# Issue point of the expert-weight prefetch inside the MoE product loop, relative to the split of the current weight tile

A Trainium2 kernel in Tile, reviewed for correctness before it was run.

## The reference

~~~python
import jax, jax.numpy as jnp
from jax import lax
import numpy as np
D_MODEL = 1024
BATCH = 1
SEQ = 512
DEPTH = 2
CTX_LEN = 256
GRID_W = 64
EPS = 1e-6
F_GROUPS = 4
F_GROUP_DIM = D_MODEL // 16
F_WIDTH = F_GROUPS * F_GROUP_DIM
M_HEADS = 4
M_HEAD_DIM = D_MODEL // 16
M_WIDTH = M_HEADS * M_HEAD_DIM
M_CONV_W = 3
M_CHUNK = 128
M_GATES = 2 * 2 * M_HEADS
A_HEADS = 8
A_NOPE = D_MODEL // 16
A_ROPE = D_MODEL // 32
A_V = D_MODEL // 16
A_WIDTH = A_HEADS * A_V
Q_LORA = 3 * D_MODEL // 8
KV_LORA = D_MODEL // 4
ROPE_BASE = 10000.0
Q_BLOCK = 128
D_MIX = F_WIDTH + M_WIDTH + A_WIDTH
IN_SIZES = (F_WIDTH, 2 * M_WIDTH, M_WIDTH, M_WIDTH, M_GATES, Q_LORA, KV_LORA, A_ROPE)
IN_COLS = sum(IN_SIZES)
N_EXPERTS = 16
EC_FACTOR = 2
EXPERT_FF = D_MODEL
kernel_name = "hybrid_fnet_mlstm_mla_ec_diffusion"
def rms_norm(x, g):
    xf = x.astype(jnp.float32)
    y = xf * lax.rsqrt(jnp.mean(xf * xf, -1, keepdims=True) + EPS)
    return (y * g.astype(jnp.float32)).astype(x.dtype)
def modulated_rms(x, g, shift, scale):
    return rms_norm(x, g) * (1 + scale) + shift
def split_in(u):
    outs = []
    start = 0
    for size in IN_SIZES:
        outs.append(u[..., start:start + size])
        start += size
    return outs
def axial_rope(n, dtype):
    rows = n // GRID_W
    row_id = jnp.repeat(jnp.arange(rows, dtype=jnp.float32), GRID_W)
    col_id = jnp.tile(jnp.arange(GRID_W, dtype=jnp.float32), rows)
    n_freq = A_ROPE // 4
    inv = ROPE_BASE ** (-jnp.arange(n_freq, dtype=jnp.float32) / n_freq)
    ang = jnp.concatenate([row_id[:, None] * inv, col_id[:, None] * inv], -1)
    return jnp.cos(ang).astype(dtype), jnp.sin(ang).astype(dtype)
def apply_rope(t, cos, sin):
    half = A_ROPE // 2
    t1, t2 = t[..., :half], t[..., half:]
    cs, sn = cos[:, None, :], sin[:, None, :]
    return jnp.concatenate([t1 * cs - t2 * sn, t1 * sn + t2 * cs], -1)
def fourier_mix(u):
    b, t, _ = u.shape
    ug = u.astype(jnp.float32).reshape(b, t, F_GROUPS, F_GROUP_DIM)
    y = jnp.fft.fft2(ug, axes=(1, 3), norm="ortho").real
    return y.reshape(b, t, F_WIDTH).astype(u.dtype)
def centred_dwconv(u, w, bias):
    pad = (M_CONV_W - 1) // 2
    y = lax.conv_general_dilated(u, w[:, None, :], window_strides=(1,), padding=[(pad, pad)],
                                 dimension_numbers=("NWC", "WIO", "NWC"), feature_group_count=u.shape[-1])
    return y + bias
def mlstm_prepare(qk, v, gates, conv_w, conv_b, ib, fb):
    b, t, _ = v.shape
    qk = jax.nn.silu(centred_dwconv(qk, conv_w, conv_b))
    q, k = qk[..., :M_WIDTH], qk[..., M_WIDTH:]
    heads = lambda a: a.reshape(b, t, M_HEADS, M_HEAD_DIM).transpose(0, 2, 1, 3)
    g = gates.astype(jnp.float32).reshape(b, t, 2, 2, M_HEADS)
    logi = (g[:, :, :, 0] + ib.astype(jnp.float32)).transpose(2, 0, 3, 1)
    logf = jax.nn.log_sigmoid(g[:, :, :, 1] + fb.astype(jnp.float32)).transpose(2, 0, 3, 1)
    return heads(q) * (M_HEAD_DIM ** -0.5), heads(k), heads(v), logi, logf
def mlstm_scan(q, k, v, logi, logf, state):
    b, h, t, d = q.shape
    nc = t // M_CHUNK
    to_chunks = lambda a: jnp.moveaxis(a.astype(jnp.float32).reshape(b, h, nc, M_CHUNK, *a.shape[3:]), 2, 0)
    xs = (to_chunks(q), to_chunks(k), to_chunks(v), to_chunks(logi), to_chunks(logf))
    tri = jnp.tril(jnp.ones((M_CHUNK, M_CHUNK), bool))
    def step(carry, inp):
        C, n, m = carry
        qc, kc, vc, ic, fc = inp
        bcum = jnp.cumsum(fc, -1)
        dmat = bcum[..., :, None] - bcum[..., None, :] + ic[..., None, :]
        dmat = jnp.where(tri, dmat, -jnp.inf)
        inter = bcum + m[..., None]
        m_t = jnp.maximum(inter, dmat.max(-1))
        w = jnp.exp(dmat - m_t[..., None])
        a = jnp.exp(inter - m_t)
        s = jnp.einsum("bhtd,bhsd->bhts", qc, kc) * w
        num = a[..., None] * jnp.einsum("bhtd,bhde->bhte", qc, C) + jnp.einsum("bhts,bhse->bhte", s, vc)
        den = a * jnp.einsum("bhtd,bhd->bht", qc, n) + s.sum(-1)
        h_out = num / jnp.maximum(jnp.abs(den), jnp.exp(-m_t))[..., None]
        btot = bcum[..., -1]
        dec = btot[..., None] - bcum + ic
        m_new = jnp.maximum(btot + m, dec.max(-1))
        ws = jnp.exp(dec - m_new[..., None])
        a_st = jnp.exp(btot + m - m_new)
        C_new = a_st[..., None, None] * C + jnp.einsum("bhs,bhsd,bhse->bhde", ws, kc, vc)
        n_new = a_st[..., None] * n + jnp.einsum("bhs,bhsd->bhd", ws, kc)
        return (C_new, n_new, m_new), h_out
    state, hs = lax.scan(step, state, xs)
    return state, jnp.moveaxis(hs, 0, 2).reshape(b, h, t, d)
def mlstm_bidirectional(ctx_m, lat_m):
    qc, kc, vc, ic, fc = ctx_m
    qx, kx, vx, ix, fx = lat_m
    b = qx.shape[0]
    zero = (jnp.zeros((b, M_HEADS, M_HEAD_DIM, M_HEAD_DIM), jnp.float32),
            jnp.zeros((b, M_HEADS, M_HEAD_DIM), jnp.float32),
            jnp.zeros((b, M_HEADS), jnp.float32))
    rev = lambda a: jnp.flip(a, axis=2)
    st_f, hc_f = mlstm_scan(qc, kc, vc, ic[0], fc[0], zero)
    _, hx_f = mlstm_scan(qx, kx, vx, ix[0], fx[0], st_f)
    st_b, hc_b = mlstm_scan(rev(qc), rev(kc), rev(vc), rev(ic[1]), rev(fc[1]), zero)
    _, hx_b = mlstm_scan(rev(qx), rev(kx), rev(vx), rev(ix[1]), rev(fx[1]), st_b)
    return hx_f + rev(hx_b), hc_f + rev(hc_b)
def mlstm_output(h, o, g):
    b, _, t, _ = h.shape
    hn = h * lax.rsqrt(jnp.mean(h * h, -1, keepdims=True) + EPS)
    hn = hn.transpose(0, 2, 1, 3).reshape(b, t, M_WIDTH) * g.astype(jnp.float32)
    return hn.astype(o.dtype) * jax.nn.sigmoid(o)
def mla_project(cq, ckv, kr, qn_g, wq_up, kvn_g, wkv_up, rope):
    b, t, _ = cq.shape
    q = (rms_norm(cq, qn_g) @ wq_up).reshape(b, t, A_HEADS, A_NOPE + A_ROPE)
    kv = (rms_norm(ckv, kvn_g) @ wkv_up).reshape(b, t, A_HEADS, A_NOPE + A_V)
    q_nope, q_rope = q[..., :A_NOPE], q[..., A_NOPE:]
    k_nope, v = kv[..., :A_NOPE], kv[..., A_NOPE:]
    k_rope = kr[:, :, None, :]
    if rope is not None:
        q_rope = apply_rope(q_rope, *rope)
        k_rope = apply_rope(k_rope, *rope)
    q = jnp.concatenate([q_nope, q_rope], -1)
    k = jnp.concatenate([k_nope, jnp.broadcast_to(k_rope, (b, t, A_HEADS, A_ROPE))], -1)
    return q, k, v
def block_attention(q, k, v):
    b, tq, h, dk = q.shape
    nb = tq // Q_BLOCK
    qb = jnp.moveaxis(q.reshape(b, nb, Q_BLOCK, h, dk), 1, 0)
    scale = dk ** -0.5
    def one(qi):
        s = jnp.einsum("bqhd,bkhd->bhqk", qi, k).astype(jnp.float32) * scale
        p = jax.nn.softmax(s, -1).astype(v.dtype)
        return jnp.einsum("bhqk,bkhd->bqhd", p, v)
    out = lax.map(one, qb)
    return jnp.moveaxis(out, 0, 1).reshape(b, tq, h * v.shape[-1])
def expert_choice_moe(h, router_w, w_gate, w_up, w_down):
    b, n, _ = h.shape
    cap = EC_FACTOR * n // N_EXPERTS
    aff = jax.nn.softmax((h @ router_w).astype(jnp.float32), -1)
    g, idx = lax.top_k(jnp.swapaxes(aff, 1, 2), cap)
    xe = jax.vmap(lambda hb, ib: hb[ib])(h, idx)
    hid = jax.nn.silu(jnp.einsum("becd,edf->becf", xe, w_gate)) * jnp.einsum("becd,edf->becf", xe, w_up)
    ye = jnp.einsum("becf,efd->becd", hid, w_down) * g[..., None].astype(h.dtype)
    bidx = jnp.arange(b)[:, None, None]
    return jnp.zeros_like(h).at[bidx, idx].add(ye)
def setup_inputs(seed: int = 0) -> dict:
    key = jax.random.key(seed)
    ks = jax.random.split(key, 24)
    nrm = lambda k, shape, s: jax.random.normal(k, shape, jnp.float32) * s
    L, D = DEPTH, D_MODEL
    return {
        "x": nrm(ks[0], (BATCH, SEQ, D), 1.0),
        "c": nrm(ks[1], (BATCH, D), 1.0),
        "ctx": nrm(ks[2], (BATCH, CTX_LEN, D), 1.0),
        "c_ctx": nrm(ks[3], (D,), 1.0),
        "ada_w": nrm(ks[4], (L, D, 6 * D), 0.5 * D ** -0.5),
        "ada_b": nrm(ks[5], (L, 6 * D), 0.01),
        "norm1_g": 1.0 + nrm(ks[6], (L, D), 0.05),
        "norm2_g": 1.0 + nrm(ks[7], (L, D), 0.05),
        "w_in": nrm(ks[8], (L, D, IN_COLS), D ** -0.5),
        "m_conv_w": nrm(ks[9], (L, M_CONV_W, 2 * M_WIDTH), M_CONV_W ** -0.5),
        "m_conv_b": nrm(ks[10], (L, 2 * M_WIDTH), 0.01),
        "m_ib": nrm(ks[11], (L, 2, M_HEADS), 0.1),
        "m_fb": 3.0 + nrm(ks[12], (L, 2, M_HEADS), 0.5),
        "m_norm_g": 1.0 + nrm(ks[13], (L, M_WIDTH), 0.05),
        "a_qnorm_g": 1.0 + nrm(ks[14], (L, Q_LORA), 0.05),
        "a_wq_up": nrm(ks[15], (L, Q_LORA, A_HEADS * (A_NOPE + A_ROPE)), Q_LORA ** -0.5),
        "a_kvnorm_g": 1.0 + nrm(ks[16], (L, KV_LORA), 0.05),
        "a_wkv_up": nrm(ks[17], (L, KV_LORA, A_HEADS * (A_NOPE + A_V)), KV_LORA ** -0.5),
        "w_out": nrm(ks[18], (L, D_MIX, D), D_MIX ** -0.5),
        "router_w": nrm(ks[19], (L, D, N_EXPERTS), D ** -0.5),
        "e_w_gate": nrm(ks[20], (L, N_EXPERTS, D, EXPERT_FF), D ** -0.5),
        "e_w_up": nrm(ks[21], (L, N_EXPERTS, D, EXPERT_FF), D ** -0.5),
        "e_w_down": nrm(ks[22], (L, N_EXPERTS, EXPERT_FF, D), EXPERT_FF ** -0.5),
        "final_g": 1.0 + nrm(ks[23], (D,), 0.05),
    }
def reference(x, c, ctx, c_ctx, ada_w, ada_b, norm1_g, norm2_g, w_in, m_conv_w, m_conv_b, m_ib, m_fb,
              m_norm_g, a_qnorm_g, a_wq_up, a_kvnorm_g, a_wkv_up, w_out, router_w, e_w_gate, e_w_up,
              e_w_down, final_g):
    b, n, _ = x.shape
    rope = axial_rope(n, x.dtype)
    for layer in range(DEPTH):
        with_ctx_out = layer < DEPTH - 1
        mod_x = (jax.nn.silu(c) @ ada_w[layer] + ada_b[layer])[:, None, :]
        mod_c = (jax.nn.silu(c_ctx) @ ada_w[layer] + ada_b[layer])[None, None, :]
        sh1x, sc1x, g1x, sh2x, sc2x, g2x = jnp.split(mod_x, 6, -1)
        sh1c, sc1c, g1c, sh2c, sc2c, g2c = jnp.split(mod_c, 6, -1)
        ux = modulated_rms(x, norm1_g[layer], sh1x, sc1x) @ w_in[layer]
        uc = modulated_rms(ctx, norm1_g[layer], sh1c, sc1c) @ w_in[layer]
        fx, qkx, vx, ox, gx, cqx, ckvx, krx = split_in(ux)
        fc, qkc, vc, oc, gc, cqc, ckvc, krc = split_in(uc)
        ya_x = fourier_mix(fx)
        lat_m = mlstm_prepare(qkx, vx, gx, m_conv_w[layer], m_conv_b[layer], m_ib[layer], m_fb[layer])
        ctx_m = mlstm_prepare(qkc, vc, gc, m_conv_w[layer], m_conv_b[layer], m_ib[layer], m_fb[layer])
        hb_x, hb_c = mlstm_bidirectional(ctx_m, lat_m)
        yb_x = mlstm_output(hb_x, ox, m_norm_g[layer])
        q_x, k_x, v_x = mla_project(cqx, ckvx, krx, a_qnorm_g[layer], a_wq_up[layer], a_kvnorm_g[layer], a_wkv_up[layer], rope)
        q_c, k_c, v_c = mla_project(cqc, ckvc, krc, a_qnorm_g[layer], a_wq_up[layer], a_kvnorm_g[layer], a_wkv_up[layer], None)
        yc_x = block_attention(q_x, jnp.concatenate([k_x, k_c], 1), jnp.concatenate([v_x, v_c], 1))
        x = x + g1x * (jnp.concatenate([ya_x, yb_x, yc_x], -1) @ w_out[layer])
        if with_ctx_out:
            ya_c = fourier_mix(fc)
            yb_c = mlstm_output(hb_c, oc, m_norm_g[layer])
            yc_c = block_attention(q_c, k_c, v_c)
            ctx = ctx + g1c * (jnp.concatenate([ya_c, yb_c, yc_c], -1) @ w_out[layer])
        hx = modulated_rms(x, norm2_g[layer], sh2x, sc2x)
        x = x + g2x * expert_choice_moe(hx, router_w[layer], e_w_gate[layer], e_w_up[layer], e_w_down[layer])
        if with_ctx_out:
            hc = modulated_rms(ctx, norm2_g[layer], sh2c, sc2c)
            ctx = ctx + g2c * expert_choice_moe(hc, router_w[layer], e_w_gate[layer], e_w_up[layer], e_w_down[layer])
    return rms_norm(x, final_g)
_drawn_inputs = setup_inputs
def setup_inputs(seed=0):
    import zlib
    import numpy as np
    out = dict(_drawn_inputs(seed))
    spreads = {}
    factors = {'ctx': 3.354,
     'ada_b': 5.25,
     'norm1_g': 4.107,
     'norm2_g': 3.535,
     'm_conv_b': 8.0,
     'm_ib': 8.0,
     'm_norm_g': 7.721,
     'a_qnorm_g': 8.0,
     'a_kvnorm_g': 8.0}
    for name, (base, spread) in spreads.items():
        noise = np.random.default_rng([zlib.crc32(name.encode()), seed]).standard_normal(out[name].shape)
        drawn = base * np.exp(spread * noise) if base else spread * noise
        out[name] = __import__('jax').numpy.asarray(drawn.astype(out[name].dtype))
    for name, factor in factors.items():
        out[name] = (out[name] * factor).astype(out[name].dtype)
    return out
~~~

## The kernel before

This version gave wrong values:

~~~text
output 0 (1, 512, 1024): relative error 9.471e-01 (under 2e-2 is asked for); farthest at (0, 69, 643): -7.1988205909729 for 4.014830112457275
~~~

Parts that the change does not touch are left out, as marked.

~~~python
import math
from contextlib import ExitStack
import numpy as np
import concourse.bass as bass
import concourse.tile as tile
from concourse import mybir
F = mybir.dt.float32
R = mybir.dt.float32r
U32 = mybir.dt.uint32
AF = mybir.ActivationFunctionType
OP = mybir.AluOpType
AX = mybir.AxisListType
L = 2
D = 1024
TX = 512
TC = 256
T = TX + TC
NT = T // 128
KD = D // 128
NE = 16
CAPX = 64
CAPC = 32
CAP = CAPX + CAPC
SEGS = ((0, TX), (TX, TC))
EPS = 1e-6
BIG = 1e30
ACTS = "natural_log_exp_and_others"
V_ADAB, V_N1, V_N2, V_CW, V_CB, V_QN, V_KVN, V_MN = 0, 48, 56, 64, 76, 80, 83, 85
V_IB, V_FB, V_LAYER = 87, 88, 89
V_FG = L * V_LAYER
V_C = V_FG + 8
NV = V_C + 16
MT_MISC, MT_QK, MT_CKV, MT_CQ, MT_O = 0, 1, 5, 7, 10
NMT = 12
# ... lines 35 to 91 left out
def _constants():
# ... lines 93 to 124 left out
    colid = np.tile(np.arange(64, dtype=f32), 8)
# ... lines 126 to 168 left out
def weave(a, b, rate):
# ... lines 170 to 175 left out
    while not all(done):
        if not done[0]:
            step(0, a)
        due = rate + due if not done[0] else 1
        while due >= 1 and not done[1]:
            step(1, b)
            due -= 1
RATE = 0.6
VEARLY = 1
XB = 2
AHEAD = 2
HALVES = (slice(0, 512), slice(512, 1024))
# ... lines 188 to 192 left out
class _Kernel:
    def __init__(self, es, tc, io, out, dbg=None):
# ... lines 195 to 199 left out
        self.ps = es.enter_context(tc.tile_pool(name="ps", bufs=2, space=bass.MemoryType.PSUM))
        self.dram = es.enter_context(tc.tile_pool(name="dram", bufs=1, space=bass.MemoryType.DRAM))
        nc.scalar.preload_act_table_set(ACTS)
        self.ring = self.pool("ring", 1)
        self.arr = sb.tile([128, 4, 1024], F, name="arr")
        self.narr = 0
        self.XT = {}
        self.vec = sb.tile([128, NV], F, name="vec")
        nc.sync.dma_start(self.vec, io["vec"])
        self.ident = sb.tile([128, 128], F, name="ident")
        nc.sync.dma_start(self.ident, io["ident"])
        self.sel = sb.tile([128, 728], F, name="sel")
        nc.sync.dma_start(self.sel, io["sel"])
        self.iota = sb.tile([128, 512], F, name="iota")
        self.ones = sb.tile([128, 128], F, name="ones")
        nc.vector.memset(self.ones, 1.0)
        self.first = sb.tile([128, 4], F, name="first")
# ... lines 217 to 219 left out
        self.mod = [[sb.tile([128, 2, 2], F, name=f"mod{l}_{j}") for j in range(24)] for l in range(L)]
        self.cs = sb.tile([128, KD, 32], F, name="cs")
        self.fillers = []
        self.sq = {}
    def pool(self, name, bufs, **kw):
        return self.es.enter_context(self.tc.tile_pool(name=name, bufs=bufs, **kw))
    def big(self):
        return self.ps.tile([128, 1024], F, name="big", tag="big", bufs=3)
    def small(self):
        return self.ps.tile([128, 512], F, name="sm", tag="sm", bufs=2)
# ... lines 230 to 260 left out
    def place(self, i, dt=F):
        return self.sb.tile([128, XB, T], dt, name=f"X{i}", tag=f"X{i}", bufs=1)
# ... lines 263 to 267 left out
    def scratch(self):
        self.nscr += 1
        return self.ring.tile([128, 1024], R, name="scr", tag=("wH", "wL")[self.nscr % 2], bufs=2)[:, 0:T].bitcast(F)
    def slot(self, dt=F, name="s3"):
        return self.s3.tile([128, T], dt, name=name, tag="s3", bufs=self.nslot)
    def square(self, m, x, w, scratch, eng=None):
# ... lines 274 to 277 left out
        s = self.sq.get(w.start, []) if m else []
        if len(s) > 1:
            eng.tensor_tensor(out=s[0][:, w], in0=s[0][:, w], in1=s[1][:, w], op=OP.add)
        self.sq[w.start] = s[0:1] + [sq]
    def rstd_cols(self, nt, dim):
# ... lines 283 to 290 left out
        c = self.sb.tile([128, 3, NT], F, name="rc", tag="rc", bufs=2)
# ... lines 292 to 295 left out
    def rstd_rows(self, nt, dim):
# ... lines 297 to 300 left out
        for a, b in zip(ends, ends[1:]):
            sums = self.sq.pop(a)
            for g in range(4):
                lo, hi = max(a, g * n), min(b, g * n + n)
                for i, x in enumerate(sums if lo < hi else ()):
                    self.mm(ps[32 * g:32 * g + 32, lo - g * n:hi - g * n], self.ones[:, 0:32], x[:, lo:hi], i == 0, i == len(sums) - 1)
        c = self.sb.tile([128, 3, 32 * NT], F, name="rr", tag="rr", bufs=1)
        v, u, r = (c[:, i, 0:n] for i in range(3))
# ... lines 309 to 327 left out
    def split(self, raw, eng=None, pool=None):
        n = raw.shape[1]
        h, lo = ((pool or self.ring).tile([128, 1024], R, name=t, tag=t, bufs=2) for t in ("wH", "wL"))
# ... lines 331 to 356 left out
    def ada(self, l, j, pool=None):
        nc = self.nc
        src = self.io["ada"][l, j]
        if pool:
            raw = pool.tile([128, 2048], F, name="raw", tag="raw", bufs=4)
# ... lines 362 to 370 left out
        row = self.sb.tile([128, 256], F, name="arow", tag="arow", bufs=2)
# ... lines 372 to 387 left out
    def attention(self, l):
# ... lines 389 to 395 left out
        with ExitStack() as es:
            P = lambda name, bufs=1, **kw: es.enter_context(tc.tile_pool(name=f"{name}{l}", bufs=bufs, **kw))
# ... lines 398 to 404 left out
            else:
                home = self.dram.tile([KD, 128, T], F, name=f"home{l}")
# ... lines 407 to 443 left out
            with tc.tile_pool(name=f"ada{l}", bufs=1, side="right") as ap:
# ... lines 445 to 456 left out
            mp = esr.enter_context(tc.tile_pool(name=f"mp{l}", bufs=1, side="right"))
            masks = mp.tile([128, 2, 128], F, name="masks")
# ... lines 459 to 498 left out
            va = mp.tile([128, NT, 4, 65], F, name="va")
# ... lines 500 to 542 left out
            self.mla(l, y, segs, w, nt, home)
            while self.fillers and self.fillers[0].layer == l:
                self.fill()
            P = lambda name: self.em.enter_context(tc.tile_pool(name=f"{name}{l}", bufs=1, side="right"))
            self.er, self.mo = P("er"), P("mo")
            self.npre = self.nsplit = 0
            self.route_begin(l, segs)
            self.xg = []
            def done(m):
                self.square(m, self.XT[m], w, self.slot)
                self.route_block(l, m, segs)
            self.out_proj(l, y, segs, lambda: [self.prefetch(l) for _ in range(6)], done)
            self.route_end(l, segs)
    def out_proj(self, l, y, segs, loaded, done):
# ... lines 557 to 568 left out
    def mlstm_rows(self, l, mp, gi, gf):
# ... lines 570 to 581 left out
        M = rw("M")
        m = mp.tile([40, 8], F, name="m")
# ... lines 584 to 589 left out
        G = [self.slot(name=f"G{d}") for d in range(2)]
# ... lines 591 to 603 left out
        Md = self.dram.tile([8, T], F, name=f"Md{l}")
# ... lines 605 to 620 left out
        ar = mp.tile([40, 8], F, name="ar")
# ... lines 622 to 626 left out
        ast = mp.tile([128, 4, 8], F, name="ast")
        nc.vector.tensor_copy(ast[:, :, 0:NT], ps[:, 0:32].rearrange("p (a b) -> p a b", b=8)[:, :, 0:NT])
        GT = mp.tile([128, NT, 2, 4, 4], F, name="GT")
# ... lines 630 to 637 left out
    def mlstm(self, l, mp, qk, va, masks, nt):
# ... lines 639 to 642 left out
        C = mp.tile([128, 2, NT, 2, 130], F, name="C")
        nc.gpsimd.memset(C.rearrange("p a b c d -> p (a b c d)"), 0.0)
        for j in range(NT - 1):
            for d in range(2):
                t = order[d][j]
                kw = mp.tile([128, 4, 64], F, name="kw", tag="kw", bufs=3)
# ... lines 649 to 664 left out
        for t in range(nt):
            sl = slice(t * 128, (t + 1) * 128)
            S = self.big()
# ... lines 668 to 671 left out
            for d in range(2):
                j = order[d].index(t)
                mb = mp.tile([128, 4, 128], F, name="mb", tag="mb", bufs=2)
# ... lines 675 to 677 left out
                E = mp.tile([128, 512], F, name="E", tag="E", bufs=2)
# ... lines 679 to 689 left out
                nm = mp.tile([128, 4, 65], F, name="nm", tag="nm", bufs=2)
                nc.vector.tensor_tensor(out=nm, in0=v4(ps[:, 512:772]), in1=col(t, d, 1).unsqueeze(2).to_broadcast([128, 4, 65]), op=OP.mult)
                nc.vector.tensor_tensor(out=nm, in0=nm, in1=v4(ps[:, 0:260]), op=OP.add)
                dn = mp.tile([128, 4], F, name="dn", tag="dn", bufs=2)
# ... lines 694 to 704 left out
    def mlstm_end(self, l, mp, so, y, nt, w):
        nc, hs = self.nc, self.hs
        ss = mp.tile([128, 3, NT * 4], F, name="ss")
        for t in range(nt):
            sq = mp.tile([128, 4, 64], F, name="sq", tag="kw", bufs=3)
# ... lines 710 to 808 left out
    def mla(self, l, y, segs, w, nt, home):
# ... lines 810 to 812 left out
        with tc.tile_pool(name=f"ma{l}", bufs=1, side="right") as wp:
            rope = wp.tile([128, 2, T], F, name="rope")
# ... lines 815 to 846 left out
            def scores(hd, blk, i):
# ... lines 848 to 855 left out
                st = wp.tile([128, 4], F, name="st", tag="st", bufs=8)
# ... lines 857 to 863 left out
            def turn(hd, blk, i, pr):
                k0, _ = keys(blk)
                kn = (T - k0) // 128
                if i == 0:
                    pts[hd, blk] = [wp.tile([128, 6, 256], R, name="pt", tag="pt", bufs=4) for _ in range(2)]
# ... lines 869 to 876 left out
            def values(hd, blk):
# ... lines 878 to 886 left out
                hv = wp.tile([64, 256], F, name="hv", tag="hv", bufs=2)
# ... lines 888 to 890 left out
            LAG = 5
            probs = {}
            prep(0)
            for n in range(len(units) + LAG + 1):
                if n < len(units):
                    u = units[n]
                    probs[n] = scores(*u)
                    if u[1:] == (0, 1) and u[0] < 7:
                        prep(u[0] + 1)
                m = n - LAG
                if 0 <= m < len(units):
                    turn(*units[m], probs.pop(m))
                m = n - LAG - 1
                if 0 <= m < len(units) and units[m][2] == 1:
                    values(*units[m][:2])
                    if units[m][1] == nt // 2 - 1:
# ... lines 907 to 913 left out
    def route_begin(self, l, segs):
        nc, mo = self.nc, self.mo
        wr = self.slot(name="wr")[:, 0:KD * NE].rearrange("p (k e) -> p k e", k=KD)
        nc.sync.dma_start(wr.rearrange("p k e -> p (k e)"), self.io["wr"][:, l * KD * NE:(l + 1) * KD * NE])
        ws = self.slot(name="ws")[:, 0:256].rearrange("p (k s e) -> p k s e", k=KD, s=2)
        wg = self.slot(name="wg")[:, 0:512].rearrange("p (k s e) -> p k s e", k=KD, s=2)
        nc.gpsimd.memset(wg, 0.0)
        for p in range(KD // 2):
            for s in range(len(segs)):
                q = slice(2 * p, 2 * p + 2)
                for o, j in ((ws[:, q, s, :], 12), (wg[:, q, s, 0:NE], 16)):
                    nc.vector.tensor_tensor(out=o, in0=wr[:, q, :], in1=self.mod[l][j + p][:, :, s:s + 1].to_broadcast([128, 2, NE]), op=OP.mult)
        self.wg, self.lsh = wg, []
        for s in range(len(segs)):
            ps = self.small()
            for k in range(KD):
                self.mm(ps[:, 0:NE], self.ones, ws[:, k, s, :], k == 0, k == KD - 1)
            self.lsh.append(mo.tile([128, NE], F, name=f"lsh{s}"))
            self.copy(self.lsh[s], ps[:, 0:NE])
        self.hsh = []
        for s in range(len(segs)):
            for i in range(2):
                ps = self.small()
                for k in range(4):
                    d = self.slot(name="dg")[:, 0:128]
                    nc.gpsimd.tensor_scalar(d, self.ident, self.md(l, 24 + 4 * i + k, s), 1.0, op0=OP.mult, op1=OP.mult)
                    self.mm(ps[:, k * 128:(k + 1) * 128], self.ones, d, True, True)
                self.hsh.append(self.slot(name="hsh")[:, 0:512])
                self.copy(self.hsh[-1], ps)
    def route_block(self, l, m, segs):
        x = self.slot(name="xg")
        for s, (a, n) in enumerate(segs):
            self.nc.scalar.activation(x[:, a:a + n], self.XT[m][:, a:a + n], AF.Copy, scale=self.md(l, 32 + m, s))
        self.xg.append(x)
        if m % 4 == 3:
            if m == 3:
                self.lps = self.big()
            for g in range(4):
                k = m - 3 + g
                for s, (a, n) in enumerate(segs):
                    self.mm(self.lps[32 * g:32 * g + 32, a:a + n], self.wg[:, k, s, :], self.XT[k][:, a:a + n], m == 3, m == KD - 1)
    def route_end(self, l, segs):
        nc, mo = self.nc, self.mo
        ctxout = len(segs) > 1
        nt = (segs[-1][0] + segs[-1][1]) // 128
        w = slice(0, 128 * nt)
        lg = self.slot(name="lg")
        self.copy(lg[:, w], self.lps[:, w])
        r = self.rstd_cols(nt, D)
        ps = self.small()
        for t in range(nt):
            self.mm(ps[:, t * NE:(t + 1) * NE], lg[:, t * 128:(t + 1) * 128], self.sel[:, 8:24], True, True)
        lv = ps[:, 0:nt * NE].rearrange("p (t e) -> p t e", e=NE)
        sm = mo.tile([128, 3, NT], F, name="sm")
        af = mo.tile([128, NT, NE], F, name="af")
        bc = lambda x: x.unsqueeze(2).to_broadcast([128, nt, NE])
        nc.vector.tensor_tensor(out=af[:, 0:nt], in0=lv, in1=bc(r), op=OP.mult)
        for s, (a, n) in enumerate(segs):
            t = slice(a // 128, (a + n) // 128)
            nc.vector.tensor_tensor(out=af[:, t], in0=af[:, t], in1=self.lsh[s].unsqueeze(1).to_broadcast([128, n // 128, NE]), op=OP.add)
        nc.vector.tensor_reduce(out=sm[:, 0, 0:nt], in_=af[:, 0:nt], axis=AX.X, op=OP.max)
        nc.vector.tensor_tensor(out=af[:, 0:nt], in0=af[:, 0:nt], in1=bc(sm[:, 0, 0:nt]), op=OP.subtract)
        nc.scalar.activation(af[:, 0:nt], af[:, 0:nt], AF.Exp)
        nc.vector.tensor_reduce(out=sm[:, 1, 0:nt], in_=af[:, 0:nt], axis=AX.X, op=OP.add)
        nc.vector.reciprocal(sm[:, 2, 0:nt], sm[:, 1, 0:nt])
        afp = mo.tile([128, 2, 96], F, name="afp")
        nc.gpsimd.memset(afp, -1.0)
        for u in range(2):
            av = afp[:, u, 0:16 * nt].rearrange("p (q e) -> p q e", e=32)[:, :, 0:NE]
            nc.vector.tensor_tensor(out=av, in0=af[:, u:nt:2], in1=sm[:, 2, u:nt:2].unsqueeze(2).to_broadcast([128, nt // 2, NE]), op=OP.mult)
        ps = self.small()
        for u in range(2):
            self.tr(ps[0:96, u * 128:(u + 1) * 128], afp[:, u, :])
        A = self.slot(name="A")[0:96, 0:256]
        nc.vector.tensor_copy(A, ps[0:96, 0:256])
        self.hd = self.dram.tile([nt * 128, D], F, name=f"hd{l}")
        for t in range(nt):
            ps = self.big()
            sl = slice(t * 128, (t + 1) * 128)
            for k in range(KD):
                self.tr(ps[:, k * 128:(k + 1) * 128], self.xg[k][:, sl])
            for i in range(2):
                h = self.slot(name="ht")[:, 0:512]
                sh, p = self.hsh[(0 if t < TX // 128 else 2) + i], ps[:, 512 * i:512 * i + 512]
                if t == 0:
                    nc.vector.scalar_tensor_tensor(h, p, r[:, t:t + 1], sh, op0=OP.mult, op1=OP.add)
                else:
                    nc.scalar.activation(h, p, AF.Copy, scale=r[:, t:t + 1])
                    nc.gpsimd.tensor_tensor(out=h, in0=h, in1=sh, op=OP.add)
                nc.sync.dma_start(self.hd[sl, 512 * i:512 * i + 512], h)
        val = mo.tile([96, CAPX], F, name="val")
        idx = mo.tile([96, CAPX], U32, name="idx")
        for j in range(CAPX // 8):
            c = slice(8 * j, 8 * j + 8)
            nc.vector.max(out=val[:, c], in_=A)
            nc.vector.max_index(out=idx[:, c], in_max=val[:, c], in_values=A)
            if j < CAPX // 8 - 1:
                nc.vector.match_replace(out=A, in_to_replace=val[:, c], in_values=A, imm_value=-1.0)
        fx = mo.tile([96, CAPX], F, name="fx")
        nc.vector.tensor_copy(fx, idx)
        mv = mo.tile([NE, 4, CAPX], F, name="mv")
        nc.vector.tensor_copy(mv[:, 0, :], val[32:48, :][:, ::-1])
        nc.vector.tensor_scalar(mv[:, 1, :], fx[32:48, :][:, ::-1], 256.0, None, op0=OP.add)
        nc.vector.tensor_tensor(out=mv[:, 2, :], in0=val[0:16, :], in1=mv[:, 0, :], op=OP.is_ge)
        nc.vector.tensor_tensor(out=mv[:, 3, :], in0=fx[0:16, :], in1=mv[:, 1, :], op=OP.subtract)
        nc.vector.tensor_tensor(out=mv[:, 3, :], in0=mv[:, 3, :], in1=mv[:, 2, :], op=OP.mult)
        nc.vector.tensor_tensor(out=fx[0:16, :], in0=mv[:, 3, :], in1=mv[:, 1, :], op=OP.add)
        nc.vector.tensor_tensor(out=val[0:16, :], in0=val[0:16, :], in1=mv[:, 0, :], op=OP.max)
        ps = self.small()
        self.tr(ps[0:64, 0:96], val)
        self.tr(ps[0:64, 96:192], fx)
        gw = mo.tile([CAP, NE], F, name="gw")
        gx = mo.tile([CAP, NE], U32, name="gx")
        ix = mo.tile([128, NE // 2], F, name="ix")
        ic = mo.tile([128, NE // 4], F, name="ic")
        nc.vector.tensor_copy(gx[0:64, :], ps[0:64, 96:112])
        if ctxout:
            nc.vector.tensor_scalar(gx[64:96, :], ps[0:32, 160:176], float(TX), None, op0=OP.add)
        nc.vector.tensor_copy(gw[0:64, :], ps[0:64, 0:16])
        for q in range(2):
            nc.vector.tensor_copy(ix[64 * q:64 * q + 64, :], ps[0:64, 96 + q:112:2])
        if ctxout:
            nc.vector.tensor_copy(gw[64:96, :], ps[0:32, 64:80])
            for q in range(4):
                nc.vector.tensor_copy(ic[32 * q:32 * q + 32, :], ps[0:32, 160 + q:176:4])
        self.routed = gw, gx, ix, ic
    def prefetch(self, l):
        i = self.npre
        self.npre += 1
        wn, e, k, c = self.plan[i]
        nk = 2048 // (c.stop - c.start)
        if i % 8 in (4, 5):
            raw = self.arr[:, 2 * (i % 8 - 4):2 * (i % 8 - 4) + 2].rearrange("p a b -> p (a b)")
        else:
            pool = (self.er, self.ring2)[i % 8 // 4]
            raw = pool.tile([128, 2048], F, name="raw", tag="raw", bufs=4 if pool is self.er else 2)
        if 6 <= i < 10:
            self.nc.gpsimd.tensor_copy(raw[0:1, 0:1], self.rows0[0:1, 0:1])
        self.nc.sync.dma_start(raw.rearrange("p (k n) -> p k n", k=nk), self.io[wn][l, e, k * 128:(k + nk) * 128, c].rearrange("(k p) n -> p k n", p=128))
        self.raws.append(raw)
    def moe(self, l):
        nc, io, tc = self.nc, self.io, self.tc
        ctxout = l < L - 1
        segs = SEGS if ctxout else SEGS[:1]
        cap = CAP if ctxout else CAPX
        w = slice(0, T if ctxout else TX)
        nt = NT if ctxout else 4
        hd = self.hd
        gw, gx, ix, ic = self.routed
        with ExitStack() as es:
            P = lambda name, **kw: es.enter_context(tc.tile_pool(name=f"{name}{l}", bufs=1, **kw))
            self.ring2 = P("ring2")
            ep = P("ep")
            def gather(e):
                xe = ep.tile([CAP, D], F, name="xe", tag="xe", bufs=2)
                nc.gpsimd.indirect_dma_start(out=xe[0:cap, :], out_offset=None, in_=hd[:, :], in_offset=bass.IndirectOffsetOnAxis(ap=gx[0:cap, e:e + 1], axis=0))
                return xe
            def turn(src, name):
                h, lo = (ep.tile([128, KD, CAP], R, name=name + x, tag=name + x, bufs=2) for x in "HL")
                for i in range(2):
                    ps = self.small()
                    for k in range(4):
                        c = (4 * i + k) * 128
                        self.tr(ps[:, k * 128:k * 128 + cap], src[0:cap, c:c + 128])
                    pv = ps.rearrange("p (k c) -> p k c", c=128)[:, :, 0:cap]
                    ks = slice(4 * i, 4 * i + 4)
                    self.copy(h[:, ks, 0:cap], pv)
                    self.low(lo[:, ks, 0:cap], pv, h[:, ks, 0:cap])
                return h, lo
            def parts(raw, k):
                self.nsplit += 1
                return self.split(raw[:, k % 2 * 1024:k % 2 * 1024 + 1024], nc.gpsimd if k in (2, 5) or self.nsplit <= 2 else None, (self.ring, self.ring2)[self.nsplit // 2 % 2])
            def product_by_halves(x, after):
                xh, xl = x
                ps = self.big()
                late = []
                for i in range(8):
                    if i % 2 == 0:
                        raw = self.raws.pop(0)
                    wh, wl = parts(raw, i)
                    now, then = [], []
                    for j in range(2):
                        k = 2 * (i % 4) + j
                        f = slice(512 * j, 512 * j + 512)
                        now.append((xh, k, wh[:, f], k == 0, False))
                        (now if i else then).append((xl, k, wh[:, f], False, False))
                        then.append((xh, k, wl[:, f], False, k == KD - 1))
                    for c, terms in ((HALVES[i // 4], now), (HALVES[max(i - 1, 0) // 4], late), (HALVES[1], then if i == 7 else [])):
                        for t, k, m, f, z in terms:
                            self.mm(ps[0:cap, c], t[:, k, 0:cap], m, f, z)
                    late = then
                    after(i, ps)
            def product(wname, e, x, mid=None):
                xh, xl = x
                ps = self.big()
                ws = {}
                def term(t, k, i, f, z):
                    for c in HALVES:
                        self.mm(ps[0:cap, c], t[:, k, 0:cap], ws[k][i][:, c], f, z)
                for k in range(KD):
                    if k % 2 == 0:
                        raw = self.raws.pop(0)
                        if self.npre < len(self.plan):
                            self.prefetch(l)
                    ws[k] = parts(raw, k)
                    term(xh, k, 0, k == 0, False)
                    if k > 0:
                        for j in ((0, 1) if k == 1 else (k,)):
                            term(xl, j, 0, False, False)
                        term(xh, k - 1, 1, False, False)
                    if k == KD - 1:
                        term(xh, k, 1, False, True)
                    if k == KD - 4 and mid:
                        mid()
                return ps
            def hidden(pg, pu, last):
                sg = ep.tile([CAP, D], F, name="sg", tag="sg", bufs=1)
                silu = nc.scalar.activation(sg[0:cap, :], pg[0:cap, :], AF.Silu)
                if last:
                    with tc.issue_after(silu.ins):
                        nc.scalar.preload_act_table_set(ACTS)
                nc.vector.tensor_tensor(out=sg[0:cap, :], in0=sg[0:cap, :], in1=pu[0:cap, :], op=OP.mult)
                return sg
            def scatter(s, sel, ms, last=False):
                a, n = SEGS[s]
                for m in ms:
                    ps = self.small()[:, 0:n]
                    c = slice(m * 128, (m + 1) * 128)
                    self.mm(ps, yt[s][0][:, c], sel, True, False)
                    self.mm(ps, yt[s][1][:, c], sel, False, True)
                    x = self.XT[m][:, a:a + n]
                    nc.vector.scalar_tensor_tensor(x, ps, self.md(l, 40 + m, s), x, op0=OP.mult, op1=OP.add)
                    if last:
                        self.square(m, self.XT[m], slice(a, a + n), lambda: self.er.tile([128, 2048], F, name="sq", tag="raw", bufs=4)[:, 0:T])
            yt = [None, None]
            kinds = ((0, slice(0, 64), 2), (1, slice(64, 96), 4))[:len(segs)]
            def weigh(e, ps, c):
                for s, rows, per in kinds:
                    q = e % per
                    if q == 0 and c.start == 0:
                        yt[s] = [ep.tile([128, D], R, name=f"y{s}", tag=f"y{s}{i}", bufs=2 if s == 0 else 1) for i in range(2)]
                    h, lo = yt[s]
                    size = rows.stop - rows.start
                    o = slice(size * q, size * (q + 1))
                    nc.scalar.activation(h[o, c], ps[rows, c], AF.Copy, scale=gw[rows, e:e + 1])
                    nc.vector.scalar_tensor_tensor(lo[o, c], ps[rows, c], gw[rows, e:e + 1], h[o, c].bitcast(F), op0=OP.mult, op1=OP.subtract)
            def onehot(e, s, per):
                n = SEGS[s][1]
                oh = ep.tile([128, 512], R, name="oh", tag="oh", bufs=2)[:, 0:n]
                nc.vector.tensor_scalar(oh, self.iota[:, 0:n], (ix, ic)[s][:, e // per:e // per + 1], None, op0=OP.is_equal)
                return oh
            def collect(e, ps):
                weigh(e, ps, slice(0, D))
                for s, rows, per in kinds:
                    if e % per == per - 1:
                        scatter(s, onehot(e, s, per), range(KD))
            def collect_last(i, ps):
                e = NE - 1
                if i == 5:
                    weigh(e, ps, HALVES[0])
                    self.oh = [onehot(e, s, per) for s, _, per in kinds]
                elif i >= 6:
                    for s, _, _ in kinds:
                        scatter(s, self.oh[s], range(2 * i - 12, 2 * i - 10), True)
                if i == 7:
                    weigh(e, ps, HALVES[1])
                    for s, _, _ in kinds:
                        scatter(s, self.oh[s], range(4, 8), True)
                    if l == L - 1:
                        self.rc = self.rstd_cols(nt, D)
            self.rows0 = gather(0)
            x = turn(self.rows0, "x")
            xe = {1: gather(1)}
            for _ in range(2):
                self.prefetch(l)
            nx = {}
            def turnx(e):
                if e < NE:
                    nx["x"] = turn(xe.pop(e), "x")
                    if e + 1 < NE:
                        xe[e + 1] = gather(e + 1)
            def turnh(sg):
                nx["h"] = turn(sg, "h")
            pg = product("eg", 0, x)
            for e in range(NE):
                sg = hidden(pg, product("eu", e, x, lambda: turnx(e + 1)), e == NE - 1)
                if e + 1 < NE:
                    x = nx["x"]
                    pg = product("eg", e + 1, x, lambda: turnh(sg))
                else:
                    turnh(sg)
                if e + 1 < NE:
                    collect(e, product("ed", e, nx["h"]))
                else:
                    product_by_halves(nx["h"], collect_last)
    def finish(self):
        nc, tc = self.nc, self.tc
        w = slice(0, TX)
        with tc.tile_pool(name="fin", bufs=1) as fp:
            for k in range(KD):
                nc.scalar.activation(self.XT[k][:, w], self.XT[k][:, w], AF.Copy, scale=self.vec[:, V_FG + k:V_FG + k + 1])
            for t in range(TX // 128):
                ps = self.big()
                sl = slice(t * 128, (t + 1) * 128)
                for k in range(KD):
                    self.tr(ps[:, k * 128:(k + 1) * 128], self.XT[k][:, sl])
                y = fp.tile([128, D], F, name="y", tag="y", bufs=4)
                for i in range(2):
                    c = slice(512 * i, 512 * i + 512)
                    if i == 0:
                        nc.scalar.activation(y[:, c], ps[:, c], AF.Copy, scale=self.rc[:, t:t + 1])
                    else:
                        nc.vector.tensor_scalar(y[:, c], ps[:, c], self.rc[:, t:t + 1], None, op0=OP.mult)
                    nc.sync.dma_start(self.out[sl, c], y[:, c])
    def build(self):
        self.plan = [(n, e, k, slice(0, D)) for e, n in [(0, "eg")] + [x for e in range(NE) for x in ((e, "eu"), (e + 1, "eg"), (e, "ed")) if x[0] < NE] for k in range(0, KD, 2)][:-4]
        self.plan += [("ed", NE - 1, k, c) for c in HALVES for k in range(0, KD, 4)]
        self.raws, self.nsplit, self.ring2 = [], 0, None
        for l in range(L):
            with ExitStack() as self.em:
                self.attention(l)
                self.moe(l)
        self.finish()
def kernel(**inputs):
    import concourse.bacc as bacc
    from concourse.bass_utils import run_bass_kernel_spmd
    arrays = {**_layout(inputs), **_constants()}
    nc = bacc.Bacc("TRN2", target_bir_lowering=False, num_devices=1)
    io = {k: nc.dram_tensor(f"in_{k}", a.shape, F, kind="ExternalInput").ap() for k, a in arrays.items()}
    out = nc.dram_tensor("out_y", (TX, D), F, kind="ExternalOutput").ap()
    with tile.TileContext(nc) as tc:
        with ExitStack() as es:
            _Kernel(es, tc, io, out).build()
    r = run_bass_kernel_spmd(nc, [{f"in_{k}": a for k, a in arrays.items()}], core_ids=[0])
    return np.ascontiguousarray(np.asarray(r.results[0]["out_y"]).reshape(1, TX, D))
~~~

## The change

The mixture-of-experts phase streams 192 weight tiles per layer through eight raw buffers: four in pool `er`, two halves of the persistent `arr` tile, and two in `ring2`. The change issues the refill for a raw buffer only after both of its 1024-column halves have been split into high and low float32r parts. Each refill therefore follows, in program order, the last read of the buffer it replaces, while the stream stays nearly eight tiles ahead.

~~~diff
--- before.py
+++ after.py
@@ -1112,11 +1112,11 @@
                         self.mm(ps[0:cap, c], t[:, k, 0:cap], ws[k][i][:, c], f, z)
                 for k in range(KD):
                     if k % 2 == 0:
                         raw = self.raws.pop(0)
-                        if self.npre < len(self.plan):
-                            self.prefetch(l)
                     ws[k] = parts(raw, k)
+                    if k % 2 == 1 and self.npre < len(self.plan):
+                        self.prefetch(l)
                     term(xh, k, 0, k == 0, False)
                     if k > 0:
                         for j in ((0, 1) if k == 1 else (k,)):
                             term(xl, j, 0, False, False)
~~~

## The check

The check is the build for the chip, then a run in the instruction-level simulator with its race detector on. The run must end, and the outputs must be finite and agree with the reference within bounds. The ways it can end:

A. it passes
B. a data race: two accesses to the same memory (SBUF, PSUM or DRAM) that nothing orders, a PSUM bank conflict among them
C. a semaphore race: a wait that different increments can meet, or an increment or clear that is not ordered with a wait and can change what the wait sees
D. deadlock or hang: instructions wait on each other for ever, whether the build finds the cycle, the simulator stops, or the run times out
E. NaN or inf turns up in an output or on the way
F. wrong values: finite, but they differ from the reference by more than the check allows
G. a read of memory that was never written or still holds another tile's data, or an access out of bounds
H. the build refuses the kernel: no space, an operand or instruction that the hardware rules do not allow, or a check of the builder such as low-precision accumulation
I. the chip stops the program with an error

## The review, before the run

**What the old order did.** Six prefetches run in `attention` and two more in `moe`, so eight tiles are outstanding when the first `raws.pop(0)` happens. At the pop of tile j, `self.npre` is j+8, and the buffer is chosen by `i % 8`. The refill therefore lands in the buffer just popped.

For `er` and `ring2` a new `pool.tile(...)` waits for the old tile's release, so the old order was only awkward there. `self.arr` is one persistent tile with no rotation. For j % 8 in (4, 5) the DMA was traced before `parts(raw, k)`, so the dependency became read-after-write and the split read tile j+8. A quarter of the expert weights were wrong, which fits a relative error of 0.947.

**New order.** `ws[k] = parts(raw, k)` runs for even k and then odd k. The prefetch follows under `k % 2 == 1`. `split` yields both `wH` and `wL` from the raw half, and the later `term` calls read only `ws`. The `arr` refill is now a write after the reads, and Tile orders it.

**Counts.** The plan holds 48 products of 4 tiles, which is 192. The 47 calls of `product` pop 188 tiles and offer 188 prefetches. Eight plus 184 reaches 192, and the guard `self.npre < len(self.plan)` stops the rest. The final `product_by_halves` pops tiles 188 to 191 (`arr`, `arr`, `ring2`, `ring2`) and prefetches nothing. `raws` is empty at the layer's end and `npre` restarts at 0.

**Plan against use.** The plan goes eg0, then eu e, eg e+1, ed e, as the loop in `moe` does. The last four tiles hold four k-blocks of 512 columns. `k = 2 * (i % 4) + j` with `f = 512 j` indexes them correctly.

**Slots.** `er` has 4 raw buffers for residues 0–3 and `ring2` has 2 for residues 6 and 7. For its slot, each refill waits only on splits already traced, so no cycle arises. `wH`/`wL` have two buffers in each of two pools. `ws[k-1]` is the oldest part still needed, so that depth suffices.

**The `rows0` gate.** Tiles 6 to 9 get `tensor_copy(raw[0:1, 0:1], self.rows0[0:1, 0:1])`. Tiles 8 and 9 are now issued at k = 1 and k = 3 of eg0. `gather(2)`, which reuses the `xe` slot of `rows0`, comes later in eu0. On GpSimd the copy for tile 8 now follows the low parts of the first two splits, which run there (`self.nsplit <= 2`). That order is natural.

**Sync queue.** Each refill waits on earlier splits, tiles 8 and 9 also on the copy from `rows0`, and nothing these need stands behind it on that queue.

**End of layer.** The `sq` tiles with tag `raw` in `er` begin after tile 187 is consumed. Layer 0 needs a fifth while four are held, but the add that frees one does not depend on the new tile. This code is unchanged and was already built and run.

**PSUM.** The start and stop flags in `product` and `product_by_halves` are unchanged. The first half's late terms close at i = 4, before `weigh` reads it at i = 5.

**Routing.** The merge of the two top-64 lists, the `+256` and `+TX` offsets and the one-hot layout agree with `SEGS`. The `yt` rows are all written before each scatter.

**Least trusted place.** Prefetches 4 and 5 overwrite all of `arr` from the `loaded` callback in `out_proj`, whose body is not shown. If a `w_out` block still sits unsplit in `arr` at that point, the same kind of overwrite happens there and wrong values remain. The callback's position cannot be read, though nothing shown suggests that it is early.

Chances: A 81%, B 2%, C 1%, D 3%, E 1%, F 9%, G 1%, H 1%, I 1%.

Forecast: A

## The result

The version passed the check.

## Why

**The refill of `arr` now follows the last read of what it replaces.** `self.arr` is allocated once, so it has no slot rotation. Tiles with `i % 8 in (4, 5)` use its two halves, and any access to a half is ordered by where the code writes it. In `product`, `ws[k] = parts(raw, k)` now runs for the even and the odd k of a tile. Only then does `if k % 2 == 1 and self.npre < len(self.plan)` call `self.prefetch(l)`. The DMA is a write after both reads, and Tile makes it wait. The terms afterwards read only the split parts in `ws`.

**The earlier version decides the point.** It is the same program except for the place of that call, and it ended with "relative error 9.471e-01". Until the plan runs out, eight tiles are in flight at each pop: six from `attention`, two from `moe`, then one prefetch per pop. The tile prefetched at the pop of tile j is therefore j+8, which goes to the same buffer.

For tile 4 the old order was pop 4, load 12 into the same half of `arr`, then split. The split waited correctly for the load and read tile 12. That is an ordered access, so it appeared as wrong numbers and not as a race. The loss covers every `arr` tile but the last two, 188 and 189, which no later prefetch of that layer overwrites. That is 46 of the 192 tiles in a layer.

**The rotating buffers.** For `er` and `ring2`, `prefetch` calls `pool.tile(...)`, which makes a new tile. Its first write needs a slot that an older tile releases after all its accesses, wherever these stand in the code. By that rule those buffers held the right data even in the old order. A run that isolates this is not shown.

**Counts.** `product` runs 47 times (1 + 16 + 15 + 15) and takes 188 tiles. It offers 188 prefetches, of which 184 pass the guard. With the first eight, that makes 192. `product_by_halves` takes the last four tiles and issues none. Moving the call leaves these counts unchanged.

**The copy from `rows0`.** `if 6 <= i < 10` covers tiles 8 and 9, which are now issued at k = 1 and k = 3 of the first product. The buffer of `rows0` is reused by `gather(2)`, called from `turnx(1)` at k = 4 of the next product. The reads come first in code order.

**A slip that would break it.** If the call stood after `parts` but still under `k % 2 == 0`, the first 1024 columns of an `arr` tile would be split in time. The second 1024, read at the odd k by `raw[:, k % 2 * 1024:k % 2 * 1024 + 1024]`, would come from tile j+8. This is not run.

**Left unsettled.** Much of the body of `split` and the whole body of `out_proj` are left out of the listing. That `split` makes every read of `raw` inside the call, and that prefetches 4 and 5 do not reach `arr` too early, are supported by the pass and not by visible lines. No run changes the order for `arr` alone.

## On a chip

The VectorE page of the Trainium skill says the compiler back end refuses a `scalar_tensor_tensor` whose SBUF inputs, pointer scalar included, start on different partitions; for odd e in `weigh`, `gw[rows, e:e + 1]` starts at partition 0 and `h[o, c]` at 64 when s is 0. The build in the check accepted this, and nothing shown says whether a run on a chip would go through that back end.

## The review in hindsight

The forecast was right. The deciding step was to separate the persistent tile from the rotating ones: "For j % 8 in (4, 5) the DMA was traced before `parts(raw, k)`, so the dependency became read-after-write and the split read tile j+8." It then followed the new order to the odd k and counted 188 offers against 184 needed prefetches.

One number is slightly too large. "A quarter of the expert weights were wrong" overlooks that tiles 188 and 189 are not overwritten before they are split, so 46 of 192 is the count. The review's own bookkeeping of the last four tiles would have given it.

The place named as least trusted, the early fill of `arr` from `out_proj`, did no harm in this run. It could not be closed from the printed lines, and keeping about a tenth of the chance on wrong values for it was reasonable.

## What to carry to other kernels

When a prefetch is moved, find for each destination whether it is a fresh tile from a pool or a slice of one long-lived tile. Under Tile, the first write to a fresh tile waits for the old one's release, while a long-lived tile follows code order, so a refill written above the last read silently hands that read the new data. Count the tiles in flight against the buffers: when the two are equal and the buffers are used in turn, the refill lands in the very buffer just taken. Such a fault is ordered under Tile, so it can show up as a wrong value against the reference and not as a race, as the version before this one did.
